# A change to a kernel

A Trainium2 kernel in raw Bass. Each change is traced through the code before it is run; then its result is given, and at the end why.

## The inputs

From the reference program:

~~~python
D_MODEL = 1024
BATCH = 1
SEQ = 1024
DEPTH = 2
GRID_W = 64
Q_BLOCK = 128
HEAD_DIM = 64
N_HEADS_A = 8
N_KV_A = 2
N_HEADS_B = 4
MLA_Q_RANK = 192
MLA_KV_RANK = 128
MLA_NOPE = 64
MLA_ROPE = 32
MLA_V = 64
N_HEADS_C = 4
DIFF_QK = 32
DIFF_V = 64
D_FF = 2816
CONV_W = 3
ROPE_BASE = 10000.0
EPS = 1e-6
A_WIDTH = N_HEADS_A * HEAD_DIM + 2 * N_KV_A * HEAD_DIM
B_WIDTH = MLA_Q_RANK + MLA_KV_RANK + MLA_ROPE
C_WIDTH = 2 * N_HEADS_C * 2 * DIFF_QK + N_HEADS_C * DIFF_V
IN_WIDTH = A_WIDTH + B_WIDTH + C_WIDTH
MIX_WIDTH = N_HEADS_A * HEAD_DIM + N_HEADS_B * MLA_V + N_HEADS_C * DIFF_V
kernel_name = 'hybrid_parallel_heads_encoder'
_drawn_inputs = setup_inputs
def setup_inputs(seed: int = 0) -> dict:
    key = jax.random.key(seed)
    ks = jax.random.split(key, 21)
    def nrm(k, shape, scale):
        return scale * jax.random.normal(k, shape, jnp.float32)
    def gain(k, shape):
        return 1.0 + 0.02 * jax.random.normal(k, shape, jnp.float32)
    L = DEPTH
    return dict(
        x=jax.random.normal(ks[0], (BATCH, SEQ, D_MODEL), jnp.float32),
        norm_attn=gain(ks[1], (L, D_MODEL)),
        w_in=nrm(ks[2], (L, D_MODEL, IN_WIDTH), D_MODEL ** -0.5),
        q_norm_a=gain(ks[3], (L, HEAD_DIM)),
        k_norm_a=gain(ks[4], (L, HEAD_DIM)),
        q_a_norm_b=gain(ks[5], (L, MLA_Q_RANK)),
        w_uq_b=nrm(ks[6], (L, MLA_Q_RANK, N_HEADS_B * (MLA_NOPE + MLA_ROPE)), MLA_Q_RANK ** -0.5),
        kv_a_norm_b=gain(ks[7], (L, MLA_KV_RANK)),
        w_ukv_b=nrm(ks[8], (L, MLA_KV_RANK, N_HEADS_B * (MLA_NOPE + MLA_V)), MLA_KV_RANK ** -0.5),
        lambda_q1_c=nrm(ks[9], (L, DIFF_QK), 0.1),
        lambda_k1_c=nrm(ks[10], (L, DIFF_QK), 0.1),
        lambda_q2_c=nrm(ks[11], (L, DIFF_QK), 0.1),
        lambda_k2_c=nrm(ks[12], (L, DIFF_QK), 0.1),
        subln_c=gain(ks[13], (L, DIFF_V)),
        w_out=nrm(ks[14], (L, MIX_WIDTH, D_MODEL), MIX_WIDTH ** -0.5),
        norm_ffn=gain(ks[15], (L, D_MODEL)),
        w_up=nrm(ks[16], (L, D_MODEL, 2 * D_FF), D_MODEL ** -0.5),
        conv_w=nrm(ks[17], (L, CONV_W, 2 * D_FF), CONV_W ** -0.5),
        conv_b=nrm(ks[18], (L, 2 * D_FF), 0.01),
        w_down=nrm(ks[19], (L, D_FF, D_MODEL), D_FF ** -0.5),
        final_norm=gain(ks[20], (D_MODEL,)),
    )
def setup_inputs(seed=0):
    import zlib
    import numpy as np
    out = dict(_drawn_inputs(seed))
    spreads = {}
    factors = {'norm_attn': 2.745,
     'q_norm_a': 8.0,
     'k_norm_a': 8.0,
     'q_a_norm_b': 8.0,
     'kv_a_norm_b': 8.0,
     'lambda_q1_c': 4.842,
     'lambda_k1_c': 8.0,
     'subln_c': 5.061,
     'norm_ffn': 2.681,
     'conv_b': 5.476,
     'final_norm': 2.952}
    for name, (base, spread) in spreads.items():
        noise = np.random.default_rng([zlib.crc32(name.encode()), seed]).standard_normal(out[name].shape)
        drawn = base * np.exp(spread * noise) if base else spread * noise
        out[name] = __import__('jax').numpy.asarray(drawn.astype(out[name].dtype))
    for name, factor in factors.items():
        out[name] = (out[name] * factor).astype(out[name].dtype)
    return out
~~~

## The kernel

This version passes the check below. Parts that the changes do not touch are left out, as marked.

~~~python
from contextlib import ExitStack
import numpy as np
import concourse.bass as bass
from concourse import mybir
F32 = mybir.dt.float32
F32R = mybir.dt.float32r
F16 = mybir.dt.float16
ALU = mybir.AluOpType
ACT = mybir.ActivationFunctionType
AX = mybir.AxisListType
P = 128
L, T, D = 2, 1024, 1024
KT = D // P
TT = T // P
HALF = 512
# ... lines 16 to 20 left out
FT = FF // P
GROUPS = FT // 2
# ... lines 23 to 51 left out
EARLY = EVENT_LIST.index(("z", 4)) + 1
SLOTS = 5
SLOT_OF = [n % SLOTS if n < EARLY else n % 2 for n in range(len(EVENT_LIST))]
V_NEXT, V_FFN, V_QG, V_KG, V_CQG, V_CKVG, V_SUB, V_LAM = 0, 8, 16, 17, 18, 20, 21, 22
V_CONV = V_LAM + 4 * CQK
V_LI = V_CONV + 4 * 2 * FT
VW = V_LI + 2
C_ID, C_ONE, C_BLK, C_SC, C_EPS = 0, P, 2 * P, 3 * P, 3 * P + 4
# ... lines 60 to 67 left out
NU = 2 * len(HEADS)
U_C, U_A = 2 * HEAD0["C"], 2 * HEAD0["A"]
# ... lines 70 to 88 left out
def build(nc, x_in, first_gain, w_in, w_uq, w_ukv, w_out, w_up, w_down, vecs, consts, dist, rope_a, rope_b, out):
    def dram(name, shape):
        return nc.dram_tensor(name, shape, F32).ap()
    qa_d, ka_d = dram("qa_d", (2, NA * HD, T)), dram("ka_d", (2, NKV * HD, T))
    qn_d, qr_d = dram("qn_d", (2, NB * NOPE, T)), dram("qr_d", (2, NB * ROPE, T))
    kn_d, kr_d = dram("kn_d", (2, NB * NOPE, T)), dram("kr_d", (2, ROPE, T))
    qc_d, kc_d = dram("qc_d", (2, NC * 2 * CQK, T)), dram("kc_d", (2, NC * 2 * CQK, T))
    v_d, vc_d = dram("v_d", (2, T, (NKV + NB) * HD)), dram("vc_d", (T, NC * HD))
    x_d = dram("x_d", (KT, P, T))
    ctx = ExitStack()
    with ctx:
        def sb(stack, name, shape, dt=F32):
            return stack.enter_context(nc.sbuf_tensor(name, shape, dt))
# ... lines 102 to 107 stand in the diff
        ident, ones, blk = cst[:, C_ID:C_ID + P], cst[:, C_ONE:C_ONE + P], cst[:, C_BLK:C_BLK + P]
        eps = cst[:, C_EPS:C_EPS + 1]
        ph13 = ExitStack()
        xT, rstd = sb(ph13, "xT", [P, KT, T]), sb(ph13, "rstd", [P, T])
        ph1 = ExitStack()
        ra, rb_ = sb(ph1, "ra", [P, 2, T]), sb(ph1, "rb_", [P, 2, T])
        z, sq, r = sb(ph1, "z", [P, 2, T]), sb(ph1, "sq", [P, T]), sb(ph1, "r", [P, T])
        e = sb(ph1, "e", [P, 2, T])
        rg = sb(ph1, "rg", [P, 4, T], F32R)
        ch, cl = sb(ph1, "ch", [P, 3, T], F32R), sb(ph1, "cl", [P, 3, T], F32R)
        wqh, wql = sb(ph1, "wqh", [P, 2, 384], F32R), sb(ph1, "wql", [P, 2, 384], F32R)
        wkh, wkl = sb(ph1, "wkh", [P, 512], F32R), sb(ph1, "wkl", [P, 512], F32R)
        ph1.close()
        ph3 = ExitStack()
        w1h, w1l = sb(ph3, "w1h", [P, 2 * KT * P], F32R), sb(ph3, "w1l", [P, 2 * KT * P], F32R)
        draw = sb(ph3, "draw", [P, 2, D])
        dnh, dnl = sb(ph3, "dnh", [P, 2, D], F32R), sb(ph3, "dnl", [P, 2, D], F32R)
        ah, al = sb(ph3, "ah", [P, QUAD, T], F32R), sb(ph3, "al", [P, QUAD, T], F32R)
        u, cv = sb(ph3, "u", [P, 2, T + 2]), sb(ph3, "cv", [P, 2, T])
        sq3 = sb(ph3, "sq3", [P, T])
# ... lines 128 to 151 left out
        ps = ctx.enter_context(nc.psum_tensor("ps", [P, 8, HALF], F32))
        def sem(name):
            return ctx.enter_context(nc.semaphore(name))
        fence = sem("fence")
        settled = {n: sem("settled_" + n) for n in ("PE", "DVE", "Activation", "Pool", "SP")}
        x_loaded, const_loaded, vec_loaded = sem("x_loaded"), sem("const_loaded"), sem("vec_loaded")
        dve_step = sem("dve_step")
        xt_done = sem("xt_done")
        x_final, x_squared, sq_added, xg_hi, xg_lo = (sem(n) for n in ("x_final", "x_squared", "sq_added", "xg_hi", "xg_lo"))
        wraw_full = [sem("wraw_full0"), sem("wraw_full1")]
        w_hi, w_lo, proj_done, z_ready = sem("w_hi"), sem("w_lo"), sem("proj_done"), sem("z_ready")
        sq_ready, sq_free, job_ready, job_free = sem("sq_ready"), sem("sq_free"), sem("job_ready"), sem("job_free")
        r_free, latent_ready, out_ready = sem("r_free"), sem("latent_ready"), sem("out_ready")
        roped, split_hi, split_lo, ring_stored = sem("roped"), sem("split_hi"), sem("split_lo"), [sem(f"ring_stored{i}") for i in range(SLOTS)]
        x_stored, rope_loaded = sem("x_stored"), sem("rope_loaded")
        stack_full, v_full = [sem("stack_full0"), sem("stack_full1")], [sem("v_full0"), sem("v_full1")]
        dtab_loaded = sem("dtab_loaded")
        scores_done, max_done, exp_done, mixed = sem("scores_done"), sem("max_done"), sem("exp_done"), sem("mixed")
        trans_done, pt_hi, pt_lo, av_done = sem("trans_done"), sem("pt_hi"), sem("pt_lo"), sem("av_done")
        ratio_done, map_scaled, mixed_first, dinv_done, norm_done, norm_copied, part_copied, o_read, o_ready, mix_hi, mix_lo = (
            sem(n) for n in ("ratio_done", "map_scaled", "mixed_first", "dinv_done", "norm_done", "norm_copied", "part_copied", "o_read", "o_ready", "mix_hi", "mix_lo"))
        lam_exp = sem("lam_exp")
        up_full, up_hi, up_lo, dn_full, dn_hi, dn_lo = (sem(n) for n in ("up_full", "up_hi", "up_lo", "dn_full", "dn_hi", "dn_lo"))
        out_full = [sem("out_full0"), sem("out_full1")]
        x_back = [sem(f"x_back{t}") for t in range(KT)]
        c_summed, c_squared, c_stat, c_root, c_inverted, c_repeated, c_spread, c_normed, c_hi, c_lo = (
            sem(n) for n in ("c_summed", "c_squared", "c_stat", "c_root", "c_inverted", "c_repeated", "c_spread", "c_normed", "c_hi", "c_lo"))
        op_done, stat_done, root_done, rstd_done = sem("op_done"), sem("stat_done"), sem("root_done"), sem("rstd_done")
# ... lines 180 to 185 stand in the diff
        def meet(eng, l, n):
            settle(eng)
            eng.drain().then_inc(fence, 1)
            eng.wait_ge(fence, l * 5 + 5 * n + 5)
        class Steps:
            def __init__(self, eng, s):
                self.eng, self.s, self.base, self.n = eng, s, 0, 0
# ... lines 193 to 196 left out
            def enter(self, i, loop, first=0):
                was = (self.base, self.n)
                self.base, self.n = (i - first) * STEPS[loop] + (self.base + self.n), 0
                return was
            def leave(self, was, loop, passes):
                assert self.n == STEPS[loop], f"STEPS {loop} = {self.n}"
                self.base, self.n = was[0], was[1] + STEPS[loop] * passes
# ... lines 204 to 221 left out
        def free_no(kind, a):
            return FREED.index((kind, a)) + 1
        READY = [x for x in JOB_LIST if x[0] not in ("scq", "sckv", "sa")]
        NR = len(READY)
        def ready_no(kind, a):
            return READY.index((kind, a))
# ... lines 228 to 235 stand in the diff
            return ap.rearrange("p (b n) -> p b n", b=2)
        LOADED, VALUES = [0, 0], [0, 0]
        LOADED0, VALUES0 = {}, {}
        for hh in range(0, NB + NC + NA, 2):
            g = HEADS[hh][0]
# ... lines 241 to 249 left out
        def down_weights(g):
            if isinstance(g, int) and g == GROUPS - 1:
# ... lines 252 to 271 left out
        def run_units(fn, eng, step=None, after_first=None, loop="dve units"):
# ... lines 273 to 278 left out
            with eng.Fori(0, LOOPS) as j:
                was = step.enter(j, loop) if step else None
# ... lines 281 to 286 left out
        def run_steps(fn, eng, step=None):
            for q in range(QUAD):
                fn(0, q)
            with eng.Fori(1, 1 + QUADS) as m:
                was = step.enter(m, "dve quad", 1) if step else None
                for q in range(QUAD):
                    fn(m, q)
            if step:
                step.leave(was, "dve quad", QUADS)
# ... lines 296 to 300 left out
        def mix_at(t_, x):
            p0, c0 = HD * x["par"], x["half"] * HALF
            return t_[p0:p0 + HD, bass.ds(x["tile"], 1), c0:c0 + HALF].rearrange("p a n -> p (a n)")
        block = ctx.enter_context(nc.Block())
        @block.sync
        def _(sp):
            sp.dma_start(cst[:, :], consts).then_inc(const_loaded, 16)
# ... lines 308 to 315 stand in the diff
                it, w, full = ITEMS[n], wslot(wraw, n % 2), wraw_full[n % 2]
                if it == "uq":
                    sp.dma_start(w[:, 0:384], w_uq[bass.ds(row, 1), 0:P, :].rearrange("a p n -> p (a n)")).then_inc(full, 16)
                    sp.dma_start(w[0:QR - P, 384:768], w_uq[bass.ds(row, 1), P:QR, :].rearrange("a p n -> p (a n)")).then_inc(full, 16)
                elif it == "ukv":
                    sp.dma_start(w[:, 0:512], w_ukv[bass.ds(row, 1), :, :].rearrange("a p n -> p (a n)")).then_inc(full, 16)
                else:
                    sp.dma_start(w, w_in[bass.ds(row, 1), it, :, :].rearrange("a p n -> p (a n)")).then_inc(full, 16)
            for n in range(4):
                raw_load(0, n, wait=n >= 2)
            meet(sp, 0, 0)
            for l in range(L):
                sp.dma_start(vec[:, :], vecs[bass.ds(l, 1), :, :].rearrange("a p n -> p (a n)")).then_inc(vec_loaded, 16)
                for i in range(2):
                    sp.dma_start(ra[:, i, :], rope_a[i]).then_inc(rope_loaded, 16)
                    sp.dma_start(rb_[:, i, :], rope_b[i]).then_inc(rope_loaded, 16)
                sp.dma_start(x_d.rearrange("k p t -> p k t"), xT[:, :, :]).then_inc(x_stored, 16)
                def store_event(kind, a):
                    n = event_no(kind, a)
                    stored = ring_stored[SLOT_OF[n]]
                    if (kind, a) in WHOLE:
                        sp.wait_ge(job_free, l * len(FREED) + free_no(kind, a))
                        i = [t for t in range(NT) if TILES[t][0] == "vc"].index(a)
                        sp.dma_start(vc_d.rearrange("(m p) c -> p m c", p=P)[:, :, i * P:(i + 1) * P],
                                     ring(kind, a, 0).bitcast(F32).rearrange("p (m c) -> p m c", m=TT)).then_inc(stored, 16)
                        return
                    for s, ready in enumerate((split_hi, split_lo)):
                        sp.wait_ge(ready, l * len(SPLITS) + split_no(kind, a))
                        src = ring(kind, a, s).bitcast(F32)
                        if kind in ("tr", "tv"):
                            c0 = 0 if kind == "tv" else (1 + a) * P
                            sp.dma_start(v_d[s].rearrange("(m p) c -> p m c", p=P)[:, :, c0:c0 + P],
                                         src.rearrange("p (m c) -> p m c", m=TT)).then_inc(stored, 16)
# ... lines 349 to 397 left out
                for t in range(NT):
# ... lines 399 to 403 left out
                    if t == 9:
                        for p in range(SLOTS):
                            last = max(n_ for n_ in range(EARLY) if SLOT_OF[n_] == p)
                            sp.wait_ge(ring_stored[p], (l * RINGS[p] + ring_dmas(last)) * 16)
# ... lines 408 to 420 left out
                def load_out(t):
                    if t >= 2:
                        sp.wait_ge(up_lo, l * (KT + FT) + t - 1)
# ... lines 424 to 437 left out
                def load_up(f):
                    sp.wait_ge(up_lo, l * (KT + FT) + KT + f)
# ... lines 440 to 442 left out
                def load_down(g):
                    if not (isinstance(g, int) and g == 0):
                        sp.wait_ge(dn_lo, l * GROUPS + g)
                    sp.dma_start(draw[:, :, :], w_down[bass.ds(l, 1), bass.ds(g * (2 * P), 2 * P), :].rearrange("a (c p) n -> p (a c) n", p=P)).then_inc(dn_full, 16)
                sp.wait_ge(scores_done, (l + 1) * NS)
                settle(sp)
                for t in range(KT):
                    sp.dma_start(xT[:, t, :], x_d[t]).then_inc(x_back[t], 16)
# ... lines 451 to 454 left out
                for f in range(3):
                    load_up(f)
                with sp.Fori(1, GROUPS - 1) as i:
                    load_up(i * 2 + 1)
                    load_up(i * 2 + 2)
# ... lines 460 to 477 stand in the diff
                for t in range(1, KT):
                    pool.wait_ge(x_squared, n0 + t + 1)
                    if t > 1:
                        pool.wait_ge(sq_added, s0 + t - 1)
                    pool.tensor_tensor(rstd[:, :], rstd[:, :], sq_bufs[t % len(sq_bufs)], ALU.add).then_inc(sq_added, 1)
            def lo_item(l, n):
                it, w = ITEMS[n], wslot(wraw, n % 2)
                pool.wait_ge(w_hi, l * NI + n + 1)
                if it == "uq":
                    pool.tensor_tensor(wql[:, 0, :], w[:, 0:384], wqh[:, 0, :].bitcast(F32), ALU.subtract)
                    pool.tensor_tensor(wql[0:64, 1, :], w[0:64, 384:768], wqh[0:64, 1, :].bitcast(F32), ALU.subtract).then_inc(w_lo, 1)
                elif it == "ukv":
                    pool.tensor_tensor(wkl[:, :], w[:, 0:512], wkh[:, :].bitcast(F32), ALU.subtract).then_inc(w_lo, 1)
                else:
                    pool.tensor_tensor(wslot(w0l, it % 2), w, wslot(w0h, it % 2).bitcast(F32), ALU.subtract).then_inc(w_lo, 1)
            for n in range(2):
                lo_item(0, n)
            add_squares(0, 0, [sq[:, :]])
            meet(pool, 0, 0)
            for l in range(L):
                for n in range(2, NI):
                    lo_item(l, n)
                def scale_output(x):
# ... lines 501 to 505 left out
                    pool.tensor_tensor(osum[rows, :], osum[rows, :], nrm[rows, :], ALU.mult).then_inc(o_ready, 1)
# ... lines 507 to 512 left out
                def mix_maps(x, q):
# ... lines 514 to 516 left out
                    pool.tensor_scalar(second_map(q), second_map(q), rinv[:, b, 2 * q + 1:2 * q + 2], None, ALU.mult).then_inc(map_scaled, 1)
                    pool.wait_ge(map_scaled, n)
                    pool.tensor_tensor(prob[:, b, q, :], second_map(q), prob[:, b, q, :], ALU.add).then_inc(mixed_first, 1)
                    pool.wait_ge(mixed_first, n)
                def sum_c():
                    for c in range(2):
                        pool.tensor_tensor(prob1a[:, c, :], xgh[:, 6 + c, :].bitcast(F32), xgl[:, 6 + c, :].bitcast(F32), ALU.add).then_inc(c_summed, 1)
# ... lines 524 to 536 left out
                def lo_out(t):
                    pool.wait_ge(up_hi, l * (KT + FT) + t + 1)
                    pool.tensor_tensor(wslot(w0l, t % 2), wslot(wraw, t % 2), wslot(w0h, t % 2).bitcast(F32), ALU.subtract).then_inc(up_lo, 1)
                def first_out():
                    lo_out(0)
                    lo_out(1)
                    pool.wait_ge(up_lo, l * (KT + FT) + 2)
# ... lines 544 to 547 left out
                def lo_up(f, par):
                    pool.wait_ge(up_hi, l * (KT + FT) + KT + f + 1)
                    pool.tensor_tensor(up_weights(par)[1][:, :], wraw[:, :], up_weights(par)[0][:, :].bitcast(F32), ALU.subtract).then_inc(up_lo, 1)
                def lo_down(g):
                    pool.wait_ge(dn_hi, l * GROUPS + g + 1)
                    pool.tensor_tensor(dnl[:, :, :], draw[:, :, :], dnh[:, :, :].bitcast(F32), ALU.subtract).then_inc(dn_lo, 1)
                def add_square(t):
# ... lines 555 to 557 left out
                    pool.tensor_tensor(rstd[:, :], rstd[:, :], sq3[:, :], ALU.add).then_inc(sq_added, 1)
                for t in range(2, KT):
                    lo_out(t)
                    if t >= 3:
                        add_square(t - 2)
                add_square(6)
                lo_up(0, 0)
# ... lines 565 to 574 stand in the diff
                act.wait_ge(*final)
                act.activation(xgh[:, t, :], xT[:, t, :], ACT.Identity, scale=gain[:, t:t + 1]).then_inc(xg_hi, 1)
            def square(t, final, s0, *bufs):
                act.wait_ge(*final)
                if t > len(bufs):
                    act.wait_ge(sq_added, s0 + t - len(bufs))
                act.activation(rstd[:, :] if t == 0 else bufs[t % len(bufs)], xT[:, t, :], ACT.Square).then_inc(x_squared, 1)
            def hi_item(l, n, wait=True):
                it, w = ITEMS[n], wslot(wraw, n % 2)
                act.wait_ge(wraw_full[n % 2], (l * RAWS[n % 2] + raw_dmas(n)) * 16)
                if it == "uq":
                    act.activation(wqh[:, 0, :], w[:, 0:384], ACT.Copy)
                    act.activation(wqh[0:64, 1, :], w[0:64, 384:768], ACT.Copy).then_inc(w_hi, 1)
                elif it == "ukv":
                    act.activation(wkh[:, :], w[:, 0:512], ACT.Copy).then_inc(w_hi, 1)
                else:
                    if wait:
                        act.wait_ge(proj_done, l * NT + it - 1)
                    act.activation(wslot(w0h, it % 2), w, ACT.Copy).then_inc(w_hi, 1)
            for n in range(2):
                hi_item(0, n, wait=False)
# ... lines 596 to 600 left out
            for l in range(L):
                def root(j, dst, scale, bias=eps):
                    act.activation(two(dst), ps[:, 4 + 2 * (j % 2):6 + 2 * (j % 2), :], ACT.Sqrt, bias=bias, scale=scale).then_inc(job_free, 1)
# ... lines 604 to 626 left out
                def job(kind, a):
                    j = job_no(kind, a)
                    if kind in ("scq", "sckv", "sa"):
                        act.wait_ge(sq_free, l * len(SQUARED) + {"scq": 2, "sckv": 3}.get(kind) if kind != "sa" else l * len(SQUARED) + SQUARED.index(a) + 1)
# ... lines 631 to 646 left out
                    elif kind == "uq" and a == 0:
                        act.activation(two(e[:, 0, :]), src, ACT.Copy, scale=SCALE_B).then_inc(job_free, 1)
# ... lines 649 to 665 left out
                def exp_item(x, i):
                    it, b = x["item0"] + i, x["half"]
                    act.wait_ge(max_done, l * NS + it + 1)
                    if x["group"] == "C":
                        q, was = i // 2, x["u"] - U_C - 1
# ... lines 671 to 678 left out
                        scale = -1.0
                    else:
                        dst, scale = prob[:, b, i, :], 1.0
                    act.activation(two(dst), score_banks(i), ACT.Exp, bias=nmx[:, b, i:i + 1],
                                   scale=scale, accum_out=rsum[:, b, i:i + 1]).then_inc(exp_done, 1)
# ... lines 684 to 727 left out
                def act_unit(x, prev, nx, after):
                    for s in range(8):
# ... lines 730 to 749 left out
                        if x["k"] == NU - 1 and s == 5:
                            act.wait_ge(c_stat, l * 2 + 2)
                            act.activation(croot[:, :], ps[:, 2, 0:4 * TT], ACT.Sqrt, bias=eps, scale=1.0 / HD).then_inc(c_root, 1)
# ... lines 753 to 757 left out
                def hi_out(t):
# ... lines 759 to 763 left out
                    act.activation(wslot(w0h, t % 2), wslot(wraw, t % 2), ACT.Copy).then_inc(up_hi, 1)
# ... lines 765 to 767 left out
                last = unit(NU - 1)
# ... lines 769 to 773 left out
                def hi_up(f, par):
                    act.wait_ge(up_full, (l * (2 * FT) + f * 2 + 2) * 16)
                    if not isinstance(f, int) or f >= 2:
                        act.wait_ge(up_done, l * (4 * FT) + f * 4 - 4)
                    elif f == 1:
                        act.wait_ge(op_done, l * KT + KT)
                    act.activation(up_weights(par)[0][:, :], wraw[:, :], ACT.Copy).then_inc(up_hi, 1)
                def hi_down(g):
                    act.wait_ge(dn_full, (l * GROUPS + g + 1) * 16)
                    if isinstance(g, int) and g == GROUPS - 1:
                        act.wait_ge(up_done, l * (4 * FT) + 4 * (FT - 1))
                    elif not (isinstance(g, int) and g == 0):
                        act.wait_ge(down_done, l * (16 * GROUPS) + g * 16)
# ... lines 787 to 798 left out
                act.wait_ge(stat_done, l + 1)
                act.activation(two(sq3[:, :]), ps[:, 4:6, :], ACT.Sqrt, bias=eps, scale=1.0 / D).then_inc(root_done, 1)
                hi_down(0)
                def mid_tap(f, c):
# ... lines 803 to 805 left out
                    act.activation(cv[:, c, :], u[:, c, 1:T + 1], ACT.Identity,
                                   scale=vec[:, bass.ds(f + (V_CONV + 2 * FT + c * FT), 1)],
                                   bias=vec[:, bass.ds(f + (V_CONV + 6 * FT + c * FT), 1)]).then_inc(tap_mid, 1)
                def gate(f):
                    act.wait_ge(conv_done, l * FT + f + 1)
                    act.activation(cv[:, 0, :], cv[:, 0, :], ACT.Silu).then_inc(silu_done, 1)
                def hi_a(m, q):
                    act.wait_ge(prod_done, l * FT + m * QUAD + q + 1)
                    if not (isinstance(m, int) and m == 0):
                        act.wait_ge(down_done, l * (16 * GROUPS) + m * 32 + (q // 2 * 16 - 16))
                    act.activation(ah[:, q, :], cv[:, 0, :], ACT.Copy).then_inc(a_hi, 1)
                def act_step(m, q):
# ... lines 818 to 821 left out
                    if isinstance(f, int) and f == FT - 1:
                        hi_down(GROUPS - 1)
                    elif not (isinstance(f, int) and f == FT - 2):
                        hi_up(f + 2, q % 2)
                    hi_a(m, q)
# ... lines 827 to 846 stand in the diff
            for s, n in ((pt_lo, PT_CREDIT), (exp_done, EXP_CREDIT), (av_done, AV_CREDIT), (o_read, O_CREDIT), (o_ready, O_CREDIT), (norm_copied, N_CREDIT), (mix_lo, MIX_CREDIT)):
                for c in range(n):
                    dve.memset(small[64:65, 6:7], 0.0).then_inc(s, 1)
                    dve.wait_ge(s, c + 1)
            def lo_gained(t, n, gain):
                dve.wait_ge(xg_hi, n)
                dve.scalar_tensor_tensor(xgl[:, t, :], xT[:, t, :], gain[:, t:t + 1], xgh[:, t, :].bitcast(F32),
                                         ALU.mult, ALU.subtract).then_inc(xg_lo, 1)
            dve.wait_ge(const_loaded, 32)
            for t in range(KT):
                dve.wait_ge(xt_done, t + 1)
                dve.tensor_copy(two(xT[:, t, :]), ps[:, 2 * (t % 2):2 * (t % 2) + 2, :]).then_inc(x_final, 1)
                if t:
                    lo_gained(t - 1, t, gain0)
            lo_gained(KT - 1, KT, gain0)
            meet(dve, 0, 0)
            for l in range(L):
                def evacuate(t):
# ... lines 865 to 872 left out
                    if t == 1:
                        dve.tensor_tensor(two(z[0:CQ1, 1, :]), ps[0:CQ1, 2:4, :], two(rstd[0:CQ1, :]), ALU.mult)
                        dve.tensor_tensor(two(e[KR0:KR1, 1, :]), ps[KR0:KR1, 2:4, :], two(rstd[KR0:KR1, :]), ALU.mult).then_inc(z_ready, 1)
# ... lines 876 to 1012 left out
                        dve.tensor_tensor(osum[rows, :], ps[rows, 6 + x["half"], :], nrm[rows, :], ALU.mult).then_inc(o_ready, 1)
                        return
                    dve.wait_ge(part_copied, l * NAB + x["ab"] + 1)
                    dve.tensor_tensor(osum[rows, :], ps[there, 6 + x["half"], :], osum[there, :], ALU.add).then_inc(o_read, 1)
                def dve_unit(x, prev, nx, after):
                    for s in range(8):
# ... lines 1019 to 1034 left out
                        if x["k"] == NU - 1 and s == 5:
                            dve.wait_ge(c_root, l + 1)
                            dve.reciprocal(cinv[:, :], croot[:, :]).then_inc(c_inverted, 1)
                def scale_c(c):
                    dve.wait_ge(c_spread, l * 2 + c + 1)
                    dve.scalar_tensor_tensor(two(prob1b[:, c, :]), two(prob1a[:, c, :]), small[:, 5:6], ps[:, 2 * c:2 * c + 2, :],
                                             ALU.mult, ALU.mult).then_inc(c_normed, 1)
# ... lines 1042 to 1054 left out
                for t in range(KT):
                    dve.wait_ge(op_done, l * KT + t + 1)
                    dve.wait_ge(x_back[t], l * 16 + 16)
                    dve.tensor_tensor(two(xT[:, t, :]), ps[:, 2 * (t % 2):2 * (t % 2) + 2, :], two(xT[:, t, :]), ALU.add).then_inc(x_final, 1)
                for t in range(KT):
                    lo_gained(t, l * 16 + 8 + t + 1, vec[:, V_FFN:V_FFN + KT])
                dve.wait_ge(root_done, l + 1)
                dve.reciprocal(rstd[:, :], sq3[:, :]).then_inc(rstd_done, 1)
                dve.wait_ge(rstd_done, l + 1)
                def conv_in(f, c):
                    base = 4 if isinstance(f, int) and f == 1 else 0
                    for b in range(2):
                        dve.wait_ge(up_done, l * (4 * FT) + f * 4 + 2 * c + b + 1)
# ... lines 1068 to 1071 left out
                def tap(f, c, k):
                    return dve.scalar_tensor_tensor(cv[:, c, :], u[:, c, k:k + T], vec[:, bass.ds(f + (V_CONV + 2 * k * FT + c * FT), 1)],
                                                    cv[:, c, :], ALU.mult, ALU.add)
# ... lines 1075 to 1081 left out
                def gate_value(f):
                    dve.wait_ge(silu_done, l * FT + f + 1)
                    dve.tensor_tensor(cv[:, 0, :], cv[:, 0, :], cv[:, 1, :], ALU.mult).then_inc(prod_done, 1)
                def lo_a(f, q):
                    dve.wait_ge(a_hi, l * FT + f + 1)
                    dve.tensor_tensor(al[:, q, :], cv[:, 0, :], ah[:, q, :].bitcast(F32), ALU.subtract).then_inc(a_lo, 1)
                def lo_up(f, par):
                    dve.wait_ge(up_hi, l * (KT + FT) + KT + f + 1)
                    dve.tensor_tensor(up_weights(par)[1][:, :], wraw[:, :], up_weights(par)[0][:, :].bitcast(F32), ALU.subtract).then_inc(up_lo, 1)
                def lo_down(g):
                    dve.wait_ge(dn_hi, l * GROUPS + g + 1)
# ... lines 1093 to 1099 stand in the diff
                    ins.then_inc(y_done, 1)
                def last_step(f, q):
                    g = GROUPS - 2
                    add_down(g, 0)
                    outer_taps(f, 1)
                    for j in range(1, 4):
# ... lines 1106 to 1112 left out
                    lo_down(GROUPS - 1)
                    for j in range(9, 16):
                        add_down(g, j)
                def dve_ffn(m, q):
                    f = m * QUAD + q
                    first = isinstance(f, int)
# ... lines 1119 to 1126 left out
                            add_down(m * 2 + (q // 2 - 1), 8 * (q % 2) + j)
                    outer_taps(f, 1)
                    if not (first and f >= FT - 2):
                        lo_up(f + 2, q % 2)
                    gate_value(f)
                    lo_a(f, q)
# ... lines 1133 to 1156 stand in the diff
            for t in range(KT):
                if t == 0:
                    pe.wait_ge(x_loaded, 16 * TT)
                if t >= 2:
                    pe.wait_ge(x_final, t - 1)
                for m in range(TT):
                    ins = pe.transpose(ps[:, 2 * (t % 2) + m // 4, (m % 4) * P:(m % 4 + 1) * P], stage[m][:, t * P:(t + 1) * P], ident)
                ins.then_inc(xt_done, 1)
            pe.drain().then_inc(fence, 1)
            def three(outs, wh_, wl_, xh, xl, start, stop):
                for n, (a, x_) in enumerate(((wh_, xh), (wl_, xh), (wh_, xl))):
                    for b in range(2):
                        ins = pe.matmul(outs[b], a, x_[:, b * HALF:(b + 1) * HALF], start=start and n == 0, stop=stop and n == 2)
                return ins
            for l in range(L):
# ... lines 1172 to 1191 left out
                def job(kind, a):
# ... lines 1193 to 1202 left out
                    elif kind == "scq":
                        squares_sum(j, 1, ones[0:64, :], sq[0:64, :], False, True).then_inc(sq_free, 1)
                        ins = None
                    elif kind in ("sckv", "sa"):
                        n = 2 if kind == "sckv" else SQUARED.index(a)
                        squares_sum(j, n, ones if kind == "sckv" else blk, sq[:, :], True, True).then_inc(sq_free, 1)
# ... lines 1209 to 1339 left out
                def out_tile(t):
                    outs = [ps[:, 2 * (t % 2) + b, :] for b in range(2)]
                    pe.wait_ge(up_lo, l * (KT + FT) + t + 1)
# ... lines 1343 to 1358 left out
                def up(f, par):
                    first = isinstance(f, int)
                    pe.wait_ge(up_lo, l * (KT + FT) + KT + f + 1)
                    wh, wl = up_weights(par)
                    if first and f == 0:
                        pe.wait_ge(x_final, l * KT + KT + KT)
                        for k in range(KT):
                            pe.wait_ge(xg_lo, l * 16 + 8 + k + 1)
                            for c in range(2):
                                o = (2 * k + c) * P
                                for n, (a, x_) in enumerate(((wh, xgh), (wl, xgh), (wh, xgl))):
                                    for b in range(2):
                                        ins = pe.matmul(ps[:, 2 * c + b, :], a[:, o:o + P], x_[:, k, b * HALF:(b + 1) * HALF],
                                                        start=k == 0 and n == 0, stop=k == KT - 1 and n == 2)
                                        if k == KT - 1 and n == 2:
                                            ins.then_inc(up_done, 1)
                        return
                    if first and f == 1:
                        pe.wait_ge(root_done, l + 1)
                    base = 4 if first and f == 1 else 0
                    for c in range(2):
                        if not (first and f == 1):
                            pe.wait_ge(u_ready, l * (2 * FT) + f * 2 - 1 + c)
                        for b in range(2):
                            for k in range(KT):
                                o = (2 * k + c) * P
                                for n, (a, x_) in enumerate(((wh, xgh), (wl, xgh), (wh, xgl))):
                                    ins = pe.matmul(ps[:, base + 2 * c + b, :], a[:, o:o + P], x_[:, k, b * HALF:(b + 1) * HALF],
                                                    start=k == 0 and n == 0, stop=k == KT - 1 and n == 2)
                            ins.then_inc(up_done, 1)
                def down(g, slot, j0, j1):
                    pe.wait_ge(dn_lo, l * GROUPS + g + 1)
# ... lines 1391 to 1397 stand in the diff
                            f, a, x_ = n // 3, (hi, lo, hi)[n % 3], (ah, ah, al)[n % 3]
# ... lines 1399 to 1404 stand in the diff
                    if isinstance(f, int) and f == 0:
                        pe.wait_ge(sq_added, l * 14 + 14)
                        for b in range(2):
                            ins = pe.matmul(ps[:, 4 + b, :], ones, rstd[:, b * HALF:(b + 1) * HALF], start=True, stop=True)
                        ins.then_inc(stat_done, 1)
                    elif isinstance(f, int) and f == FT - 1:
                        down(GROUPS - 2, (2 * GROUPS - 4) % QUAD, 0, 16)
                    elif not (isinstance(f, int) and f in (1, FT - 2)):
                        pe.wait_ge(u_ready, l * (2 * FT) + f * 2)
# ... lines 1414 to 1431 stand in the diff
    cst[:, C_ID:C_ID + P] = np.eye(P)
    cst[:, C_ONE:C_ONE + P] = 1.0
    cst[:, C_BLK:C_BLK + P] = np.kron(np.eye(2), np.ones((HD, HD)))
    for t in range(2):
        for p in range(P):
# ... lines 1437 to 1439 left out
    j = np.arange(DW)[None, :] - (T - P)
    dist = np.abs(np.arange(P)[:, None] - j).astype(np.float16)
    def rope(dim, copies):
        nf = dim // 4
        inv = (f(10000.0) ** (-np.arange(nf, dtype=f) / f(nf))).astype(f)
        rows, cols = (np.arange(T) // GRID_W).astype(f), (np.arange(T) % GRID_W).astype(f)
# ... lines 1446 to 1495 left out
~~~

## The check

Each version is built for the chip and then run in the instruction-level simulator with its race detector on. The run must end, and the outputs must be finite and agree with the reference within bounds. A version can fail by a data race, a semaphore race, a deadlock, NaN or inf, wrong values, a read of memory that it has not written, or a refusal by the build. The simulator fills memory that was never written with NaN and refuses most reads of bytes that still belong to an earlier tile.

## Change 1, to the kernel above

~~~diff
--- before.py
+++ after.py
@@ -102,6 +102,7 @@
         vec, cst = sb(ctx, "vec", [P, VW]), sb(ctx, "cst", [P, CW])
         gain0 = sb(ctx, "gain0", [P, KT])
         small = sb(ctx, "small", [P, 10])
+        yroot, yinv = sb(ctx, "yroot", [P, TT]), sb(ctx, "yinv", [P, TT])
         xgh, xgl = sb(ctx, "xgh", [P, KT, T], F32R), sb(ctx, "xgl", [P, KT, T], F32R)
         wraw = sb(ctx, "wraw", [P, 2 * KT * P])
         w0h, w0l = sb(ctx, "w0h", [P, 2 * KT * P], F32R), sb(ctx, "w0l", [P, 2 * KT * P], F32R)
@@ -180,6 +181,7 @@
         up_done, u_ready, tap_mid, conv_done, silu_done, prod_done, a_hi, a_lo = (
             sem(n) for n in ("up_done", "u_ready", "tap_mid", "conv_done", "silu_done", "prod_done", "a_hi", "a_lo"))
         down_done, y_done = sem("down_done"), sem("y_done")
+        half_squared, half_added = sem("half_squared"), sem("half_added")
         fin_ready, fin_trans, fin_copied, out_stored = sem("fin_ready"), sem("fin_trans"), sem("fin_copied"), [sem(f"out_stored{i}") for i in range(4)]
         def settle(eng):
             eng.sem_inc(settled[eng.engine.name], 1)
@@ -228,8 +230,22 @@
         def item_no(t):
             return ITEMS.index(t)
         stage = [z[:, 0, :], z[:, 1, :], e[:, 0, :], e[:, 1, :], ra[:, 0, :], ra[:, 1, :], rb_[:, 0, :], rb_[:, 1, :]]
-        def out_slot(t):
-            return (e, ra)[t // 2 % 2][:, t % 2, :]
+        def down_part(l, g, j):
+            last = l == L - 1 and isinstance(g, int) and g == GROUPS - 1
+            return (j % KT, j // KT) if last else (j // 2, j % 2)
+        def half(a, j):
+            t, b = j % KT, j // KT
+            return a[:, t, b * HALF:(b + 1) * HALF]
+        def half_square(j):
+            if j % KT == 0:
+                return rstd[:, j // KT * HALF:(j // KT + 1) * HALF]
+            return cv[:, j % 4 // 2, j % 2 * HALF:(j % 2 + 1) * HALF]
+        def half_of(a, n):
+            return a[:, n * HALF:(n + 1) * HALF]
+        GAINED = [half_of(a, n) for a in (z[:, 0, :], z[:, 1, :], e[:, 0, :], e[:, 1, :], wraw[:, 0:T], wraw[:, T:2 * T]) for n in range(2)]
+        SCALED = [half_of(a, n) for a in (u[:, 0, 0:T], u[:, 1, 0:T], sq3[:, :], sq[:, :], r[:, :]) for n in range(2)]
+        def fin_bank(j):
+            return ps[:, {8: 4, 9: 5, 10: 6, 11: 7, 15: 4}.get(j, 1 + j % 3), :]
         def score_banks(i):
             return ps[:, 2 * ((i + 1) % 2):2 * ((i + 1) % 2) + 2, :]
         def two(ap):
@@ -308,8 +324,8 @@
             sp.dma_start(gain0[:, :], first_gain).then_inc(const_loaded, 16)
             for m in range(TT):
                 sp.dma_start(stage[m], x_in[m * P:(m + 1) * P, :]).then_inc(x_loaded, 16)
-            def raw_load(l, n, wait=True, row=None):
-                row = l if row is None else row
+            def raw_load(l, n, wait=True):
+                row = l
                 if wait:
                     sp.wait_ge(w_lo, l * NI + n - 1)
                     settle(sp)
@@ -460,18 +476,20 @@
                     load_down(i)
                 load_up(FT - 1)
                 load_down(GROUPS - 1)
-                sp.wait_ge(up_lo, (l + 1) * (KT + FT))
-                settle(sp)
-                for n in range(4):
-                    raw_load(l + 1, n, wait=n >= 2, row=(l + 1) % L)
-                meet(sp, l, 1)
-                settle(sp)
-            for t in range(KT):
-                sp.wait_ge(fin_copied, t + 1)
-                sp.dma_start(out.rearrange("(m p) d -> p m d", p=P)[:, :, t * P:(t + 1) * P],
-                             out_slot(t).rearrange("p (m d) -> p m d", m=TT)).then_inc(out_stored[t % 4], 16)
+                if l < L - 1:
+                    sp.wait_ge(up_lo, (l + 1) * (KT + FT))
+                    settle(sp)
+                    for n in range(4):
+                        raw_load(l + 1, n, wait=n >= 2)
+                    meet(sp, l, 1)
+                    settle(sp)
+            for j in range(2 * KT):
+                t, b = j % KT, j // KT
+                sp.wait_ge(fin_copied, j + 1)
+                sp.dma_start(out.rearrange("(m p) d -> p m d", p=P)[:, 4 * b:4 * b + 4, t * P:(t + 1) * P],
+                             SCALED[j % len(SCALED)].rearrange("p (m d) -> p m d", m=4)).then_inc(out_stored[j % 4], 16)
             for s in out_stored:
-                sp.wait_ge(s, 16 * KT // 4)
+                sp.wait_ge(s, 16 * 2 * KT // 4)
         @block.gpsimd
         def _(pool):
             def add_squares(n0, s0, sq_bufs):
@@ -565,10 +583,20 @@
                 add_square(7)
                 lo_up(1, 1)
                 lo_down(0)
-                for n in range(2):
-                    lo_item(l + 1, n)
-                add_squares(l * 16 + 16, l * 14 + 14, [cv[:, 0, :], cv[:, 1, :]])
-                meet(pool, l, 1)
+                if l < L - 1:
+                    for n in range(2):
+                        lo_item(l + 1, n)
+                    add_squares(l * 16 + 16, l * 14 + 14, [cv[:, 0, :], cv[:, 1, :]])
+                    meet(pool, l, 1)
+            n = 0
+            for j in range(2 * KT):
+                if j % KT in (0, KT - 1):
+                    continue
+                pool.wait_ge(half_squared, j + 1)
+                if n:
+                    pool.wait_ge(half_added, n)
+                pool.tensor_tensor(half_square(j // KT * KT), half_square(j // KT * KT), half_square(j), ALU.add).then_inc(half_added, 1)
+                n += 1
         @block.scalar
         def _(act):
             def gained(t, gain, final):
@@ -827,20 +855,32 @@
                     if q % 2 and not (isinstance(f, int) and f in (1, FT - 1)):
                         hi_down(m * 2 + q // 2)
                 run_steps(act_step, act)
-                act.wait_ge(up_done, l * (4 * FT) + 4 * FT)
-                for n in range(2):
-                    hi_item(l + 1, n, wait=False)
-                for t in range(KT):
-                    final = (y_done, (l + 1) * (16 * GROUPS) - 16 + 2 * t + 2)
-                    gained(t, vec[:, V_NEXT:V_NEXT + KT], final)
-                    square(t, final, l * 14 + 14, cv[:, 0, :], cv[:, 1, :])
-                meet(act, l, 1)
-            act.wait_ge(stat_done, L + 1)
-            act.activation(r[:, 0:TT], ps[:, 4, 0:TT], ACT.Sqrt, bias=eps, scale=1.0 / D).then_inc(root_done, 1)
-            for t in range(KT):
-                if t >= 2:
-                    act.wait_ge(fin_trans, t - 1)
-                act.activation(z[:, t % 2, :], xT[:, t, :], ACT.Identity, scale=vec[:, V_NEXT + t:V_NEXT + t + 1]).then_inc(fin_ready, 1)
+                if l < L - 1:
+                    act.wait_ge(up_done, l * (4 * FT) + 4 * FT)
+                    for n in range(2):
+                        hi_item(l + 1, n, wait=False)
+                    for t in range(KT):
+                        final = (y_done, (l + 1) * (16 * GROUPS) - 16 + 2 * t + 2)
+                        gained(t, vec[:, V_NEXT:V_NEXT + KT], final)
+                        square(t, final, l * 14 + 14, cv[:, 0, :], cv[:, 1, :])
+                    meet(act, l, 1)
+            def root_half(b):
+                act.wait_ge(stat_done, L + b + 1)
+                act.activation(yroot[:, 4 * b:4 * b + 4], ps[:, 0, 4 * b:4 * b + 4], ACT.Sqrt, bias=eps, scale=1.0 / D).then_inc(root_done, 1)
+            for j in range(2 * KT):
+                t = j % KT
+                act.wait_ge(y_done, L * (16 * GROUPS) - 16 + j + 1)
+                if j >= 4 and (j - 4) % KT == KT - 1:
+                    act.wait_ge(stat_done, L + (j - 4) // KT + 1)
+                elif j >= 4 and (j - 4) % KT:
+                    act.wait_ge(half_added, (KT - 2) * ((j - 4) // KT) + (j - 4) % KT)
+                act.activation(half_square(j), half(xT, j), ACT.Square).then_inc(half_squared, 1)
+                if j >= len(GAINED):
+                    act.wait_ge(fin_trans, j - len(GAINED) + 1)
+                act.activation(GAINED[j % len(GAINED)], half(xT, j), ACT.Identity, scale=vec[:, V_NEXT + t:V_NEXT + t + 1]).then_inc(fin_ready, 1)
+                if j == KT + 2:
+                    root_half(0)
+            root_half(1)
         @block.vector
         def _(dve):
             step = Steps(dve, dve_step)
@@ -1093,7 +1133,7 @@
                     hi, lo = down_weights(g)
                     dve.tensor_tensor(lo, draw[:, :, :], hi.bitcast(F32), ALU.subtract).then_inc(dn_lo, 1)
                 def add_down(g, j):
-                    t, b = j // 2, j % 2
+                    t, b = down_part(l, g, j)
                     dve.wait_ge(down_done, l * (16 * GROUPS) + g * 16 + j + 1)
                     xs = xT[:, t, b * HALF:(b + 1) * HALF]
                     ins = dve.tensor_tensor(xs, ps[:, 4 + j % 4, :], xs, ALU.add)
@@ -1133,24 +1173,36 @@
                     if q % 2 and not (first and f == 1):
                         lo_down(m * 2 + q // 2)
                 run_steps(dve_ffn, dve, step)
+                def scale_half(j):
+                    b = j // KT
+                    dve.wait_ge(fin_trans, j + 1)
+                    if j >= len(SCALED):
+                        was = j - len(SCALED)
+                        dve.wait_ge(out_stored[was % 4], 16 * (was // 4 + 1))
+                    dve.tensor_tensor(SCALED[j % len(SCALED)].rearrange("p (m d) -> p m d", m=4), fin_bank(j).rearrange("p (m d) -> p m d", m=4),
+                                      yinv[:, 4 * b:4 * b + 4].unsqueeze(2).to_broadcast([P, 4, P]), ALU.mult).then_inc(fin_copied, 1)
+                def invert_half(b):
+                    dve.wait_ge(root_done, L + b + 1)
+                    dve.reciprocal(yinv[:, 4 * b:4 * b + 4], yroot[:, 4 * b:4 * b + 4]).then_inc(rstd_done, 1)
+                    dve.wait_ge(rstd_done, L + b + 1)
                 for j in range(16):
                     add_down(GROUPS - 1, j)
-                    if j % 2:
+                    if l < L - 1 and j % 2:
                         dve.wait_ge(y_done, l * (16 * GROUPS) + 16 * (GROUPS - 1) + j + 1)
                         if j > 2:
                             lo_gained(j // 2 - 1, l * 16 + 16 + j // 2, vec[:, V_NEXT:V_NEXT + KT])
-                lo_gained(KT - 1, l * 16 + 24, vec[:, V_NEXT:V_NEXT + KT])
-                meet(dve, l, 1)
-            dve.wait_ge(root_done, L + 1)
-            dve.reciprocal(r[:, TT:2 * TT], r[:, 0:TT]).then_inc(rstd_done, 1)
-            dve.wait_ge(rstd_done, L + 1)
-            for t in range(KT):
-                dve.wait_ge(fin_trans, t + 1)
-                if t >= 4:
-                    dve.wait_ge(out_stored[t % 4], 16 * (t // 4))
-                dve.tensor_tensor(out_slot(t).rearrange("p (m d) -> p m d", m=TT),
-                                  ps[:, 2 * (t % 2):2 * (t % 2) + 2, :].rearrange("p b (m d) -> p (b m) d", m=4),
-                                  r[:, TT:2 * TT].unsqueeze(2).to_broadcast([P, TT, P]), ALU.mult).then_inc(fin_copied, 1)
+                    if l == L - 1 and j >= KT + 3:
+                        if j == KT + 3:
+                            invert_half(0)
+                        scale_half(j - KT - 3)
+                if l < L - 1:
+                    lo_gained(KT - 1, l * 16 + 24, vec[:, V_NEXT:V_NEXT + KT])
+                    meet(dve, l, 1)
+            for j in range(5, KT):
+                scale_half(j)
+            invert_half(1)
+            for j in range(KT, 2 * KT):
+                scale_half(j)
         @block.tensor
         def _(pe):
             pe.wait_ge(const_loaded, 32)
@@ -1391,7 +1443,7 @@
                     pe.wait_ge(a_lo, l * FT + g * 2 + 2)
                     hi, lo = down_weights(g)
                     for j in range(j0, j1):
-                        t, b = j // 2, j % 2
+                        t, b = down_part(l, g, j)
                         if j >= 4 or not (isinstance(g, int) and g == 0):
                             pe.wait_ge(y_done, l * (16 * GROUPS) + g * 16 + j - 3)
                         for n in range(6):
@@ -1399,6 +1451,27 @@
                             ins = pe.matmul(ps[:, 4 + j % 4, :], a[:, f, t * P:(t + 1) * P], x_[:, slot + f, b * HALF:(b + 1) * HALF],
                                             start=n == 0, stop=n == 5)
                         ins.then_inc(down_done, 1)
+                        if l == L - 1 and isinstance(g, int) and g == GROUPS - 1:
+                            if j == KT + 2:
+                                stat_half(0)
+                            elif j > KT + 2:
+                                fin_transpose(j - KT - 3)
+                def stat_half(b):
+                    pe.wait_ge(half_added, (KT - 2) * (b + 1))
+                    pe.wait_ge(half_squared, KT * (b + 1))
+                    for m in range(4):
+                        for n, j in enumerate((KT * b, KT * b + KT - 1)):
+                            ins = pe.matmul(ps[:, 0, 4 * b + m:4 * b + m + 1], half_square(j)[:, m * P:(m + 1) * P], ones[:, 0:1], start=n == 0, stop=n == 1)
+                    ins.then_inc(stat_done, 1)
+                def fin_transpose(j):
+                    pe.wait_ge(fin_ready, j + 1)
+                    if 8 <= j < 12:
+                        pe.wait_ge(y_done, L * (16 * GROUPS) - 16 + j + 5)
+                    elif j >= 3:
+                        pe.wait_ge(fin_copied, {12: 7, 13: 8, 14: 6, 15: 9}.get(j, j - 2))
+                    for m in range(4):
+                        ins = pe.transpose(fin_bank(j)[:, m * P:(m + 1) * P], GAINED[j % len(GAINED)][:, m * P:(m + 1) * P], ident)
+                    ins.then_inc(fin_trans, 1)
                 def pe_step(m, q):
                     f = m * QUAD + q
                     up(f, q % 2)
@@ -1414,18 +1487,13 @@
                         down(m * 2 + (q // 2 - 1), 2 - q // 2 * 2, 8 * (q % 2), 8 * (q % 2) + 8)
                 run_steps(pe_step, pe)
                 down(GROUPS - 1, (2 * GROUPS - 2) % QUAD, 0, 16)
-                pe.drain().then_inc(fence, 1)
-            pe.wait_ge(fence, L * 5 + 5)
-            for m in range(TT):
-                ins = pe.matmul(ps[:, 4, m:m + 1], rstd[:, m * P:(m + 1) * P], ones[:, 0:1], start=True, stop=True)
-            ins.then_inc(stat_done, 1)
-            for t in range(KT):
-                pe.wait_ge(fin_ready, t + 1)
-                if t >= 2:
-                    pe.wait_ge(fin_copied, t - 1)
-                for m in range(TT):
-                    ins = pe.transpose(ps[:, 2 * (t % 2) + m // 4, (m % 4) * P:(m % 4 + 1) * P], z[:, t % 2, m * P:(m + 1) * P], ident)
-                ins.then_inc(fin_trans, 1)
+                if l < L - 1:
+                    pe.drain().then_inc(fence, 1)
+            for j in range(5, 2 * KT - 1):
+                fin_transpose(j)
+                if j == KT + 3:
+                    stat_half(1)
+            fin_transpose(2 * KT - 1)
 def shape_constants():
     f = np.float32
     cst = np.zeros((P, CW), f)
~~~

### Trace

1. Hunks in order.
 - `yroot`, `yinv`: two [P, 8] fp32 tensors, 64 bytes per partition.
 - Semaphores `half_squared`, `half_added`.
 - `out_slot` goes. New helpers: `down_part`, `half`, `half_square` (rstd, cv), `GAINED` (12 halves of z, e, wraw), `SCALED` (10 halves of u, sq3, sq, r), `fin_bank`.
 - `raw_load` loses `row`.
 - SP: next-layer loads and meet only when `l < L - 1`; 16 stores on `out_stored[j % 4]`.
 - Pool: same guard; 12 half adds.
 - ACT: same guard; 16 squares and gains; two `root_half`.
 - DVE: `add_down` through `down_part`; `scale_half`, `invert_half` woven into the last adds.
 - PE: `down` through `down_part`, `stat_half` and `fin_transpose` woven in; last drain guarded.

2. Removed meets. The fence targets are 5 after meet(0,0) and 10 after meet(0,1). SP, Pool, ACT, DVE and PE all skip the last one, and the final `pe.wait_ge(fence, L * 5 + 5)` is gone as well, so the counts stay balanced. `raw_load(l + 1, ...)` now runs only with l+1 = 1, so `row = l` is right. Whether any hidden call passes `row` is not visible.

3. Do the new buffers overlay live data? Their stacks differ: ph1 closes before ph3 opens. Assuming the two share a base (KiB): ra 0-8, rb_ 8-16, z 16-24, sq 24-28, r 28-32, e 32-40; w1h 0-8, w1l 8-16, draw 16-24, dnh 24-32, dnl 32-40, ah 40-56, al 56-72, u from 72, then cv and sq3. So z is draw, sq and r are dnh, e is dnl.
 The last group's weights come from hidden `down_weights(GROUPS - 1)`. ACT gates them on `up_done` 4*(FT-1), which suggests the even up-weight buffer rather than dnh/dnl. `hi_up` waits on `op_done` for f = 1, so the odd buffer appears to be w0 and the even one w1, that is ra and rb_, which the new lists avoid. ACT first writes z after the first last-group add, which follows `dn_lo` and therefore both reads of draw. Reads of dnh/dnl by group GROUPS-2 precede on PE, whose matmuls complete in order. On that reading the overlay is clean, though the return value is hidden.

4. cv, rstd and wraw. `down` waits on `a_lo` up to FT, so the last `lo_a` and `gate_value` are done before any last `y_done`. The squares into cv and rstd therefore follow. wraw's last reader, `lo_up(FT - 1)`, precedes `up(FT - 1)` and so the last down.

5. Reuse in `half_square`. j=1..4 write cv quarters 1,2,3,0. j=5 waits half_added 1, j=6 waits 2, j=7 waits 3. j=8 goes to rstd's second half. j=9 waits 5, j=10 waits 6; j=11 reuses quarter 3, which held square 7, and waits `stat_done` L+1, the matmul that read it. j=12 reuses quarter 0, covered by j=8's wait for 4. j=13, 14, 15 wait 7, 8, 9, matching Pool adds for j=9, 10, 11. Pool chains its adds with `half_added`. No read is stale here.

6. Statistics. rstd's half holds squares 0 to 6; `stat_half` adds the half for 7 by a second accumulating matmul. Each column's start and stop pair finishes before the next start, so clearing the bank's bits loses nothing. `stat_half(1)` writes bank 0 after half_squared 16, and ACT issues `root_half(0)` after j=10, earlier in its FIFO. No same-bank clash follows.

7. Transpose banks for j=0..15: 1,2,3,1,2,3,1,2,4,5,6,7,1,2,3,4. j=3..7 wait fin_copied j-2, the previous user. j=8 waits for 13 adds, and add 12 was bank 4's last; j=11 waits for 16. j=12 needs scale 6 (7), j=13 scale 7 (8), j=14 scale 5 (6), j=15 scale 8 (9). All match.

8. Deadlock? PE: down 10, then `stat_half(0)` needs squares 0..7, hence adds 0..7, which DVE can do. ACT passes j=10, then root. DVE add 11 needs down 11, then `invert_half(0)`, then scale 0 after transpose 0. Transpose 3 at down 14 needs scale 0, available. Down 14 needs 11 adds, available. After the loop, transpose 11 needs GAINED 11; ACT j=12 waits fin_trans 1. `stat_half(1)` precedes transpose 12, and `invert_half(1)` needs only that. Transpose 15 needs scale 8, which is after the inversion. The chain advances.

9. Operands. `scale_half` takes one PSUM input plus an SBUF broadcast, legal for VectorE. yinv is written before use, ordered by `rstd_done`. Pool touches only SBUF.

10. Output slots. DVE at j=10 reuses SCALED[0]:
 `dve.wait_ge(out_stored[was % 4], 16 * (was // 4 + 1))`
 with was = 0: out_stored[0] >= 16. SP issues store j after `sp.wait_ge(fin_copied, j + 1)` and increments `out_stored[j % 4]`. Stores 0, 4 and 8 all use out_stored[0].
 Does anything keep store 4 from being in flight with store 0? Its only condition is fin_copied 5, reached after scale 4; scales 0 to 9 wait on no `out_stored`, and SP has no wait on it until the end. So before DVE's wait at j=10, stores 0, 4 and 8 can all be outstanding on one semaphore, worth up to 48.

11. The removed code had four output slots and four semaphores; slot t's writer waited 16*(t//4) before store t could issue, so each semaphore had one DMA in flight. That pairing is broken: ten slots share four semaphores.
 The Trainium skill (DMA: Bandwidth & Descriptors) says that with two DMAs in flight on one semaphore a lower multiple of 16 can be reached before the earlier DMA landed, since the later one's engine completions fill the count, and that completion is not FIFO per issuing engine. So `>= 16` can be met by parts of stores 0, 4 and 8.
 The same holds at was = 1 (stores 1, 5, 9), was = 2 (2, 6, and possibly 10, since SP issues it on fin_copied 11), and on to was = 5 with threshold 32. A following overwrite of SCALED[0] may also race with store 0's read. The closing waits for 64 are total counts and sound.

12. Weighing: the arithmetic, banks and cross-engine chains hold. The fault is the output semaphore: the ambiguous wait comes first, the data overlap is its consequence. The increments are unordered on every schedule, so a checker that does not assume FIFO DMA completion is forecast to report a semaphore race. The remaining doubt is whether it treats one queue's stores as ordered.

Verdict before the run: it fails with a semaphore race (chance of passing: 24 in 100).

### Result

The version failed with a semaphore race.

~~~text
SemaphoreRace: DVE (I-9630) waits for semaphore $209 out_stored0 >= 16, which can be met by SP (I-954) (incremented it to 16) and also by SP (I-962) (incremented it to 32): on hardware the wait may pass after either.
~~~

## Trying a fix

Steps 10 and 11 found this: DVE I-9630 waits `out_stored0` >= 16, met by SP I-954 or I-962, stores sharing index `j % 4`. Each of the ten `SCALED` slots needs its own semaphore; then a slot's second store follows the wait for its first.

~~~diff
--- before.py
+++ after.py
@@ -183,5 +183,5 @@
         down_done, y_done = sem("down_done"), sem("y_done")
         half_squared, half_added = sem("half_squared"), sem("half_added")
-        fin_ready, fin_trans, fin_copied, out_stored = sem("fin_ready"), sem("fin_trans"), sem("fin_copied"), [sem(f"out_stored{i}") for i in range(4)]
+        fin_ready, fin_trans, fin_copied, out_stored = sem("fin_ready"), sem("fin_trans"), sem("fin_copied"), [sem(f"out_stored{i}") for i in range(10)]
         def settle(eng):
             eng.sem_inc(settled[eng.engine.name], 1)
@@ -488,7 +488,7 @@
                 sp.wait_ge(fin_copied, j + 1)
                 sp.dma_start(out.rearrange("(m p) d -> p m d", p=P)[:, 4 * b:4 * b + 4, t * P:(t + 1) * P],
-                             SCALED[j % len(SCALED)].rearrange("p (m d) -> p m d", m=4)).then_inc(out_stored[j % 4], 16)
-            for s in out_stored:
-                sp.wait_ge(s, 16 * 2 * KT // 4)
+                             SCALED[j % len(SCALED)].rearrange("p (m d) -> p m d", m=4)).then_inc(out_stored[j % len(SCALED)], 16)
+            for i, s in enumerate(out_stored):
+                sp.wait_ge(s, 16 * len(range(i, 2 * KT, len(SCALED))))
         @block.gpsimd
         def _(pool):
@@ -1179,5 +1179,5 @@
                     if j >= len(SCALED):
                         was = j - len(SCALED)
-                        dve.wait_ge(out_stored[was % 4], 16 * (was // 4 + 1))
+                        dve.wait_ge(out_stored[was % len(SCALED)], 16 * (was // len(SCALED) + 1))
                     dve.tensor_tensor(SCALED[j % len(SCALED)].rearrange("p (m d) -> p m d", m=4), fin_bank(j).rearrange("p (m d) -> p m d", m=4),
                                       yinv[:, 4 * b:4 * b + 4].unsqueeze(2).to_broadcast([P, 4, P]), ALU.mult).then_inc(fin_copied, 1)
~~~

Store 10 + s is issued after `fin_copied` reaches 11 + s, hence after DVE's wait for store s, so no other increment can meet that 16. The closing waits become 32 for slots 0 to 5 and 16 for slots 6 to 9. Six more semaphores are needed; number 209 suggests room below 256. A fault that the first message hid, likely in the unseen `down_weights` overlay, is the remaining risk, and it is judged modest. Chance of passing: 85 in 100.

The patched version passed the check.

The run confirms the patched version under the simulator; it was not run on a chip. The patch cures the fault and gives up no overlap, at the price of six more semaphores. "Each of the ten `SCALED` slots needs its own semaphore" is too strong: slots 6 to 9 are stored once and meet only the closing waits. The `down_weights` overlay, a guess at left-out lines in the forecast, raised no failure.

## Why change 1 failed

A lower multiple of 16 names the DMAs that it counts only if each other DMA that raises the same semaphore is issued after the wait has passed, or after the DMAs that it counts have completed. That two stores may each meet the wait comes from the message; the DMA page of the Trainium skill supports it. Before the change, slot and semaphore were both chosen by `t % 4`, and a slot's writer waited for its last store.

By that page a chip could be harmed too: DVE could overwrite `SCALED[0]` while store 0 still reads it (not run).

The trace in hindsight. The trace's forecast was right. Step 10 decided it by counting stores 0, 4 and 8, up to 48, on one semaphore before the wait at j = 10; step 11 gave the rule and the old code's protection.

Step 8 errs, harmlessly, where it says "`invert_half(1)` needs only that", meaning `stat_half(1)`. It waits for `root_done` L + 2 from `root_half(1)`, which follows all sixteen ACT trips, and DVE issues it after scales 5 to 7.

Step 2 (hidden callers of `raw_load`) and step 3 (hidden `down_weights`, assumed layout) rested on left-out lines. The failing run settles step 12's doubt about same-queue ordering. The overwrite named in step 11 is gone in the patched version.

To carry over. When a change gives a DMA output ring more slots, count the completion semaphores against the slots: a slot's reuse wait is sound only if each store on that semaphore that it does not count is issued after the wait has passed, or after the stores that it counts have completed.
